# A change to a kernel

A Trainium2 kernel in raw Bass. Each change is traced through the code before it is run; then its result is given, and at the end why.

## The inputs

From the reference program:

~~~python
D_MODEL = 1024
BATCH = 1
SEQ = 512
DEPTH = 1
DEC_BATCH = 8
DEC_SEQ = 4
PAST_LEN = 1024
PAGE_SIZE = 128
EPS = 1e-6
SSD_HEAD_DIM = 64
SSD_INNER = D_MODEL
SSD_HEADS = SSD_INNER // SSD_HEAD_DIM
SSD_GROUPS = 4
SSD_HPG = SSD_HEADS // SSD_GROUPS
SSD_STATE = 128
SSD_CONV = 4
SSD_CHUNK = 128
SSD_CONV_DIM = SSD_INNER + 2 * SSD_GROUPS * SSD_STATE
ATT_HEADS = 8
ATT_HEAD_DIM = 128
ATT_KV_HEADS = 2
ATT_GROUP = ATT_HEADS // ATT_KV_HEADS
IDX_HEADS = 8
IDX_DIM = 64
TOPK_MAX = 256
Q_BLOCK = 128
N_BUCKETS = 32
MAX_DISTANCE = 128
SC_WIDTH = D_MODEL
SC_KERNEL = 3
N_EXPERT_GROUPS = 4
EXPERTS_PER_GROUP = 8
N_EXPERTS = N_EXPERT_GROUPS * EXPERTS_PER_GROUP
EXPERT_FF = 256
TOP_K_EXPERTS = 2
N_IN = sum(IN_SIZES)
kernel_name = "hybrid_ssd_dsa_shortconv_hmoe_step"
F32 = jnp.float32
~~~

## The kernel

This version passes the check below. Parts that the changes do not touch are left out, as marked.

~~~python
from collections import defaultdict
from contextlib import ExitStack
import numpy as np
import concourse.bass as bass
from concourse import mybir
F32 = mybir.dt.float32
I32 = mybir.dt.int32
U32 = mybir.dt.uint32
ACT = mybir.ActivationFunctionType
ALU = mybir.AluOpType
AX = mybir.AxisListType.X
P = 128
D = 1024
DC = D // P
SEQ = 512
QT = SEQ // P
NB, NS = 8, 4
NEW = NB * NS
NT = SEQ + NEW
HALF = NT // 2
NSEQ = 1 + NB
# ... lines 22 to 26 left out
H_ATT, DH, KV = 8, 128, 2
# ... lines 28 to 33 left out
K_SSD, K_SC = 4, 3
# ... lines 35 to 40 left out
NP = NE // 2
# ... lines 42 to 127 left out
        self.eng, self.sem, self.counts = eng, sem, counts
# ... lines 129 to 135 left out
    def at(self, start, *dims, parts=P, base=0):
        n = int(np.prod(dims))
        assert start + n <= self.size, (start, dims, self.size)
        v = self.t[base:base + parts, start:start + n]
        if len(dims) == 2:
            v = v.rearrange("p (a b) -> p a b", b=dims[1])
        if len(dims) == 3:
            v = v.rearrange("p (a b c) -> p a b c", b=dims[1], c=dims[2])
        return v
def build(nc, ins, outs):
    ctx = ExitStack()
    with ctx:
        in_use = []
        def sem(name):
            in_use.append(nc.alloc_semaphore(name=name))
            return in_use[-1]
# ... lines 152 to 159 left out
        A = Arena(ctx.enter_context(nc.sbuf_tensor("arena", [P, size], F32)), size)
# ... lines 161 to 168 left out
        def param(name, parts=P):
            at, w = PARAM_AT[name]
            return A.at(a_param + at, w, parts=parts)
        mods = A.at(take(48 * NSEQ), 48, NSEQ)
# ... lines 173 to 183 left out
        xT = A.at(a_x, DC, NT)
# ... lines 185 to 205 left out
        psum = ctx.enter_context(nc.psum_tensor("psum", [P, 8, 512], F32))
        pair = [psum[:, 2 * i:2 * i + 2, 0:HALF] for i in range(4)]
        QUARTERS = tuple((NEW * j, NEW) for j in range(4))
        QUARTER = NT // 4
# ... lines 210 to 283 left out
        def weight_sum(dve, n, sums, k, link, order=(0, 1)):
# ... lines 285 to 370 left out
        with nc.Block() as block:
            @block.sync
            def _(sp):
                first_params, first_consts = PARAM_AT["norm2"][0], CONST_AT["upto"][0]
                sp.dma_start(A.at(a_param, first_params), ins["params"][:, 0:first_params]).then_inc(s_par, 16)
                for n in range(4):
                    load_tile(sp, n)
                sp.dma_start(A.at(a_const, first_consts), ins["consts"][:, 0:first_consts]).then_inc(s_in, 16)
                for n in range(4, RING):
                    load_tile(sp, n)
                sp.dma_start(xT, ins["x"]).then_inc(s_x, 16)
                load_tiles(sp, RING, T_KI + 3)
                sp.dma_start(A.at(a_const + first_consts, CONST_W - first_consts),
                             ins["consts"][:, first_consts:CONST_W]).then_inc(s_in, 16)
                sp.dma_start(A.at(a_param + first_params, PARAM_W - first_params),
                             ins["params"][:, first_params:PARAM_W]).then_inc(s_in, 16)
                load_tiles(sp, T_KI + 3, T_KI + RING)
            @block.scalar
            def _(act):
# ... lines 390 to 392 left out
                def rows_out(g):
                    act.wait_ge(w_used, 4 * g + 4)
                    act.activation(mrow1[:, g * 512:g * 512 + 512], psum[:, ROWS_BANK[g], :],
                                   ACT.Copy).then_inc(s_mrow1, 1)
# ... lines 397 to 401 left out
                for c in range(DC):
                    act.activation(sqT[:, c, :], xT[:, c, :], ACT.Square).then_inc(s_sq, 1)
                act.wait_ge(s_ss, 1)
                act.activation(rstd, psum[:, 0, 0:QUARTER], ACT.Sqrt, bias=eps_col[:, 0:1],
                               scale=1.0 / D).then_inc(s_std, 1)
                rows_out(2)
                for c in range(DC):
# ... lines 409 to 412 left out
                    act.activation(hT[:, c, 0:SEQ], sqT[:, c, 0:SEQ], ACT.Identity,
                                   bias=mods[:, c, 0:1], scale=gain[:, 0, c, 0:1]).then_inc(s_h, 1)
            @block.tensor
            def _(pe):
                pe.wait_ge(s_csilu, 1)
                pe.wait_ge(s_pad, 1)
                def turn_rows(g):
                    pe.wait_ge(s_mrow1, g + 1)
                    for n in range(4 * g, 4 * g + 4):
                        mm = pe.matmul(psum[:, TURN_BANK[g], n * NSEQ:(n + 1) * NSEQ],
                                       lhsT=mrow1[:, n * P:n * P + P],
                                       rhs=const("stack")[:, 0:NSEQ], start=True, stop=True)
                    return mm
# ... lines 426 to 438 left out
                turn_rows(1).then_inc(s_modps, 1)
# ... lines 440 to 446 left out
                turn_rows(2).then_inc(s_modps, 1)
# ... lines 448 to 460 left out
                turn_rows(3).then_inc(s_modps, 1)
                first_tile(1, DC).then_inc(w_used, 1)
            @block.vector
            def _(dve):
                link = link_of(dve, v_link1)
                dve.memset(c_silu[:, :, NSEQ:32], 0.0).then_inc(s_pad, 1)
# ... lines 467 to 477 left out
                def x_normed(c):
                    dve.tensor_tensor(quarters(sqT[:, c, :]), quarters(xT[:, c, :]),
                                      psum[:, 0:4, 0:QUARTER], ALU.mult).then_inc(s_xn, 1)
# ... lines 481 to 504 left out
            def _(sp):
                sp.dma_start(page_tab[:], ins["page_table"]).then_inc(s_pt, 16)
                load_tiles(sp, T_KI + RING, T_Q)
                sp.wait_ge(s_ev2, 1)
                write(sp, outs["ki"], kiT[0:D_IDX, :])
                load_tiles(sp, T_Q, T_Z + RING)
                sp.wait_ge(s_took2, 7 * 3)
                write(sp, outs["k"], kT)
                sp.wait_ge(s_ev2, 4)
                write(sp, outs["v"][:, 0:4, :], v_tok[:, 0:4, :])
                write(sp, outs["v"][0:NEW, 4, :], v_tok[0:NEW, 4, :])
            @block.gpsimd
            def _(pool):
                pool.wait_ge(s_pt, 16)
                for a in range(2):
                  with pool.Fori(0, NB // 2) as b:
                    of_seq = [pool.value_load(page_tab[0:1, bass.ds(b * PAGES + (a * (NB // 2) * PAGES + j), 1)],
                                              min_val=0, max_val=POOL - 1) for j in range(PAGES)]
                    for j in range(PAGES):
                        pool.dma_start(
                            kidx[64 * a:64 * a + 64, bass.ds(b, 1), j * PAGE:(j + 1) * PAGE].rearrange(
                                "p a n -> p (a n)"),
                            ins["pages_i"][bass.ds(of_seq[j], 1)].rearrange("a p n -> (a p) n"),
                        ).then_inc(s_kidx, 16)
# ... lines 529 to 607 left out
            def _(act):
# ... lines 609 to 631 left out
                for k, (qt, h) in enumerate(IDX_UNITS):
# ... lines 633 to 636 left out
                    act.activation(rb[:, k % 2, 0:w], psum[:, 4 + k % 4, 0:w], ACT.Relu,
                                   scale=relu_scale).then_inc(s_relu, 1)
# ... lines 639 to 771 left out
            def _(sp):
                load_tiles(sp, T_Z + RING, T_SHORT + RING)
                sp.wait_ge(s_cgst, 8)
                write(sp, outs["sc_conv"], sc_state)
            @block.gpsimd
            def _(pool):
                sum_link = link_of(pool, s_wsum3)
                pool.wait_ge(s_in, 16 * 3)
                def fill_rows(lo, hi):
                    for m in range(lo, hi):
                        pool.memset(xb[:, m, 0:3], 0.0)
                        last = pool.tensor_copy(
                            seq_new(xb[:, m, :], SEG_P, SEG_S, 0, 3),
                            param("conv_prev").rearrange("p (m b k) -> p m b k", b=NB, k=3)[:, m])
# ... lines 786 to 793 left out
                def prefix(m):
                    pool.tensor_copy(seq_new(cg[:, m % 2, :], SSEG_P, SSEG_S, 0, 2),
                                     param("sc_prev").rearrange("p (m b k) -> p m b k", b=NB, k=2)[:, m]
# ... lines 797 to 833 left out
            def _(pe):
# ... lines 835 to 870 left out
                def modulation_turn(g):
                    pe.wait_ge(s_mrow, g + 1)
                    for q in range(4):
                        mm = pe.matmul(psum[:, 7, q * NSEQ:(q + 1) * NSEQ], lhsT=mrow[:, q * P:q * P + P],
                                       rhs=const("stack")[:, 0:NSEQ], start=True, stop=True)
# ... lines 876 to 952 left out
            def _(act):
                def first_out(w):
# ... lines 955 to 958 left out
                    act.activation(parts_of(w)[0], bank3(w, 0), ACT.Copy).then_inc(s_first3, 1)
                def block_out(w):
                    act.wait_ge(s_prod3, 6 * w + 5)
                    row = rows_of(w)[0]
                    if w >= Z_FIRST:
                        if w == Z_FIRST + 2:
                            act.wait_ge(s_out, FIRST_OUTS)
                        act.activation(row[:, 0:HALF], bank3(w, 0), ACT.Copy).then_inc(s_first3, 1)
                    elif w < XB_FIRST:
# ... lines 968 to 972 left out
                        act.activation(row[:, 0:HALF], bank3(w, 0), ACT.Copy).then_inc(s_first3, 1)
                    else:
                        act.activation(row[:, 3:3 + HALF], bank3(w, 0), ACT.Copy).then_inc(s_first3, 1)
                def queries_spread():
                    act.wait_ge(s_qz0, 1)
                    for b in range(NB):
                        for kv in range(KV):
                            last = act.activation(
                                qz[:, kv, b, 16 * kv:16 * kv + 16].rearrange("p (g t) -> p g t", t=NS),
                                qT[:, GRP * kv:GRP * kv + GRP, SEQ + NS * b:SEQ + NS * b + NS], ACT.Copy,
                                scale=DH ** -0.5)
                    last.then_inc(s_qz, 1)
                def conv_first(j):
# ... lines 986 to 991 left out
                    act.activation(cacc[:, j % 2, :], xb[:, m, 0:LX], ACT.Identity,
                                   bias=param("conv_b")[:, m:m + 1],
                                   scale=param("conv_w").rearrange("p (m k) -> p m k", k=K_SSD)[:, m, 0:1]
# ... lines 995 to 999 left out
                for u in range(N_MAIN + 1):
# ... lines 1001 to 1003 left out
                    if u in (1, 2, 4):
# ... lines 1005 to 1009 left out
                        for a in range(2):
                            act.activation(rs[:, 2 * (kc % 2) + a, 0:w], psum[:, 4 + 2 * (kc > 0) + a, 0:w], ACT.Relu,
                                           scale=relu_scale).then_inc(s_srelu, 1)
                    k = u - A0
                    if 3 <= k < NU + 3:
                        qt, h = A_UNITS[k - 3]
                        act.wait_ge(s_pv, k - 2)
                        act.activation(qT[:, h, qt * P:qt * P + P], psum[:, 6, 0:P], ACT.Copy).then_inc(s_o, 1)
                    if 2 <= k < NU + 2:
# ... lines 1019 to 1022 left out
                        act.activation(pt4[:, 0:w], psum[:, 5, 0:w], ACT.Copy).then_inc(s_ptout, 1)
                    if u % 6 == 0 and u:
# ... lines 1025 to 1028 left out
                        act.activation(mrow, psum[:, 7, :], ACT.Copy).then_inc(s_mrow, 1)
                    if u % 2 == 0 and u < 2 * N_SEVEN:
                        first_out(u // 2)
                    if 1 <= k <= NU:
                        w = (A_UNITS[k - 1][0] + 1) * P
                        act.wait_ge(s_esum, k)
                        act.activation(sp4[:, (k - 1) % 3, 0:w], sp4[:, (k - 1) % 3, 0:w], ACT.Copy,
                                       scale=esum[:, k - 1:k]).then_inc(s_prob, 1)
# ... lines 1037 to 1060 left out
            def _(dve):
# ... lines 1062 to 1090 left out
                def conv(j):
                    m = XB_ROWS[j]
                    dve.wait_ge(s_conv0, j + 1)
                    w = param("conv_w").rearrange("p (m k) -> p m k", k=K_SSD)[:, m, :]
# ... lines 1095 to 1101 left out
                def short(m):
# ... lines 1103 to 1111 left out
                    w = param("sc_w").rearrange("p (m k) -> p m k", k=K_SC)[:, m, :]
# ... lines 1113 to 1121 left out
                def modulation_out(g):
                    dve.wait_ge(s_mturn, g + 1)
                    at = T_KI + 4 * g
                    dve.tensor_tensor(
                        mods[:, at:at + 4, :], psum[:, 7, 0:4 * NSEQ].rearrange("p (m n) -> p m n", n=NSEQ),
                        param("ada_b")[:, at:at + 4].unsqueeze(2).to_broadcast([P, 4, NSEQ]),
# ... lines 1128 to 1261 left out
            def _(sp):
                sp.wait_ge(s_scd, 8)
                sp.wait_ge(w_used, pair_done(N_SEVEN - 2))
                pages_in(sp, 0)
                sp.wait_ge(s_out, outs_written[0])
            @block.gpsimd
            def _(pool):
                first = [page_numbers(pool, k, 0, 0) for k in range(2)]
                pool.wait_ge(s_scd, 8)
                for k in range(2):
                    pool.wait_ge(w_used, pair_done(N_SEVEN - 2 + k))
                    eight_pages(pool, k, 0, 0, first[k], s_kvs[k] if k else s_kv0)
                pages_in(pool, 1)
# ... lines 1275 to 1373 left out
            def _(act):
# ... lines 1375 to 1392 left out
                for a in range(2):
# ... lines 1394 to 1400 left out
                    if a == 0:
                        act.wait_ge(s_v6, 1)
                        act.activation(sp_e, sp_e, ACT.Exp).then_inc(a_link5, 1)
                        act.activation(a_neg, param("a_log"), ACT.Exp)
                        act.wait_ge(a_link5, 1)
                        act.activation(sp_e, sp_e, ACT.Ln, bias=1.0).then_inc(s_e6, 1)
                    else:
                        act.wait_ge(s_small6, 1)
                        act.activation(dte, psum[:, 3, 80:160].rearrange("p (a b) -> p a b", b=H_SSD), ACT.Exp)
                        act.activation(cs5, psum[:, 3, 0:80].rearrange("p (a b) -> p a b", b=H_SSD), ACT.Copy)
                        act.activation(cs_rows, psum[:, 4, 0:P], ACT.Copy).then_inc(s_csout, 1)
# ... lines 1412 to 1415 left out
                    act.activation(pts[:, 0:4, :], psum[:, 3, :].rearrange("p (j n) -> p j n", n=P), ACT.Copy)
                    act.activation(pts[:, 4:8, :], psum[:, 4, :].rearrange("p (j n) -> p j n", n=P), ACT.Copy)
                    act.activation(ptn, psum[0:NEW, 6, 2 * P:3 * P], ACT.Copy).then_inc(s_stout, 1)
# ... lines 1419 to 1421 left out
                    act.activation(o5, psum[:, 6, 0:256], ACT.Copy).then_inc(s_o5, 1)
                    sigmoid(8 * a + 7)
                    act.wait_ge(s_ot, a + 1)
                    for b4 in range(4):
                        at = SEQ + NS * (4 * a + b4)
                        for kv in range(KV):
                            row = 256 + kv * P + 32 * b4 + 16 * kv
                            last = act.activation(
                                qT[:, GRP * kv:GRP * kv + GRP, at:at + NS],
                                psum[:, 6, row:row + 16].rearrange("p (g t) -> p g t", t=NS), ACT.Copy)
# ... lines 1432 to 1435 left out
            def _(dve):
# ... lines 1437 to 1439 left out
                link(dve.tensor_tensor(dt5, small[:, :, 0:H_SSD],
                                       param("dt_bias").unsqueeze(1).to_broadcast([P, 5, H_SSD]), ALU.add))
# ... lines 1442 to 1574 left out
        b2seq = A.at(a_const + CONST_AT["rel_cols"][0], 36, parts=NSEQ)
        seq_sel = A.at(a_const + CONST_AT["rel_cols"][0] + 36, NEW, parts=NSEQ)
        b2 = param("c").rearrange("p (a b) -> p a b", b=36)
        assert PARAM_AT["c"][1] == 72
        router = param("router").rearrange("p (c n) -> p c n", n=36)
# ... lines 1580 to 1587 left out
        with nc.Block() as block:
            @block.gpsimd
            def _(pool):
# ... lines 1591 to 1601 left out
                pool.tensor_copy(seq_sel.rearrange("p (b t) -> p b t", t=NS),
                                 const("ident", NSEQ)[:, 1:NSEQ].unsqueeze(2).to_broadcast([NSEQ, NB, NS])
# ... lines 1604 to 1644 left out
            def _(act):
                def early_out(k, func=ACT.Copy):
# ... lines 1647 to 1652 left out
                for k, (i, g) in enumerate(C_UNITS):
# ... lines 1654 to 1666 left out
                    if g == 0:
                        act.wait_ge(s_t6b, i + 1)
                        act.activation(btok, psum[:, 0, :], ACT.Copy).then_inc(s_btok, 1)
# ... lines 1670 to 1679 left out
                for a in range(2):
                    act.activation(bm7[:, a, :], psum[:, 3, :], ACT.Copy,
                                   scale=const("quarter_seq")[:, a:a + 1]).then_inc(s_bm, 1)
# ... lines 1683 to 1693 left out
                for a, bank in enumerate((4, 6)):
                    last = act.activation(ysb7[:, 512 * a:512 * a + 512], psum[:, bank, :], ACT.Copy)
# ... lines 1696 to 1867 left out
            def _(dve):
# ... lines 1869 to 1922 left out
                def post(k):
# ... lines 1924 to 1926 left out
                    for j in range(2):
                        m = 2 * g + j
                        x_ = xb[:, m, i * P:i * P + P]
                        dve.scalar_tensor_tensor(x_, x_, param("d_skip")[:, m:m + 1],
# ... lines 1931 to 1954 left out
            def _(pool):
                pool.wait_ge(s_gp, 8)
                pool.wait_ge(s_new, NEW_CARRIED)
                pool.wait_ge(s_dec, 1)
                for a, gp in ROUNDS7:
                    for j in (2, 3):
                        st = part_of(a, gp, j).rearrange("p (h n) -> p h n", n=P_SSD)
                        pool.tensor_tensor(st, st, decays_of(a, gp, j), ALU.mult).then_inc(s_stdec, 1)
            @block.vector
            def _(dve):
# ... lines 1965 to 1975 left out
                link(dve.tensor_tensor(yn, xn[:, 0:8, :], param("d_skip").unsqueeze(2).to_broadcast(
# ... lines 1977 to 2010 left out
            def _(sp):
                for b in range(NB):
                    sp.wait_ge(s_sud, 8 * (b // 4) + 4 + b % 4 + 1)
                    write(sp, outs["ssm_s"][:, b * D:(b + 1) * D], states[:, b, :])
            @block.sync
            def _(sp):
                sp.wait_ge(s_gy, 1)
                sp.dma_start(merged, short_dram.rearrange("m p n -> p m n")).then_inc(s_shin, 16)
                sp.wait_ge(s_out, outs_written[0])
                load_tiles(sp, T_MERGE + 2 * RING, T_END)
            @block.scalar
            def _(act):
                def sigmoid(e):
                    act.wait_ge(w_used, T_MERGE + 2 * (EARLY + e) + 2)
                    act.activation(halves(sg8[:, e % 2, :]), pairs_of(e)[1], ACT.Sigmoid).then_inc(s_sig, 1)
                act.wait_ge(s_b2ps, 1)
                act.activation(b2seq, psum[0:NSEQ, 2, 0:36], ACT.Copy).then_inc(s_b2seq, 1)
                act.wait_ge(s_ss8, 1)
                act.wait_ge(s_new, NEW_OFF)
                act.activation(rs8, psum[:, 0:2, 0:NT // 2], ACT.Sqrt, bias=eps_col[:, 0:1],
                               scale=1.0 / 256).then_inc(s_std8, 1)
                act.wait_ge(s_b2ps, 2)
                act.activation(b2[:, 0, :], psum[:, 3, 0:36], ACT.Copy)
                act.activation(b2[0:NEW, 1, :], psum[0:NEW, 3, 64:100], ACT.Copy).then_inc(s_b2, 1)
                for e in range(LATE):
                    sigmoid(e)
                for w in range(0, N_SEVEN, 2):
                    act.wait_ge(s_took, 7 * w + 7)
                    act.activation(sgw, sgw, ACT.Sigmoid).then_inc(s_sigw, 1)
            @block.tensor
            def _(pe):
                def shift_by_sequence():
                    for c in range(DC):
                        mm = pe.matmul(psum[0:NSEQ, 2, 0:36], lhsT=mods[:, 24 + c, :], rhs=router[:, c, :],
                                       start=(c == 0), stop=(c == DC - 1))
                    mm.then_inc(s_b2ps, 1)
                def shift_logits():
                    pe.wait_ge(s_b2seq, 1)
                    pe.wait_ge(s_ad7, 2)
                    pe.matmul(psum[:, 3, 0:36], lhsT=const("ident", NSEQ)[:, 0:1].to_broadcast([NSEQ, P]), rhs=b2seq,
# ... lines 2051 to 2054 left out
                def group_sums():
                    for m in range(8):
                        g = m // 2
                        pe.wait_ge(s_sq8, m + 1)
                        for q in range(4):
                            mm = pe.matmul(psum[32 * q:32 * q + 32, g // 2, (g % 2) * QUARTER:(g % 2 + 1) * QUARTER],
                                           lhsT=const("ones")[:, 0:32], rhs=sq8[m][:, q * QUARTER:(q + 1) * QUARTER],
                                           start=(m % 2 == 0), stop=(m % 2 == 1))
                    mm.then_inc(s_ss8, 1)
                def spread_rstd(r):
# ... lines 2065 to 2069 left out
                    for q in range(4):
                        lo = 32 * q
                        mm = pe.matmul(psum[:, q, 0:2 * QUARTER],
# ... lines 2073 to 2122 left out
            def _(dve):
# ... lines 2124 to 2150 left out
                def normed(r):
                    dve.wait_ge(s_sp8, r + 1)
                    for m in range(4 * r, 4 * r + 4):
                        g = m // 2 % 2
                        dve.scalar_tensor_tensor(in_quarters(zT[:, m, :]), in_quarters(zT[:, m, :]),
                                                 param("ssm_norm")[:, m:m + 1],
                                                 psum[:, 0:4, g * QUARTER:(g + 1) * QUARTER],
# ... lines 2158 to 2198 left out
            def per_seq(cols):
                return cols[:, 1:NSEQ].unsqueeze(2).to_broadcast([P, NB, NS])
            (s_onehot, s_idx, s_gath, s_scat, s_rows, s_xps, s_xsb, s_gu, s_act, s_silu12, s_aps,
             s_asb) = (sem(n) for n in (
                "slot_onehot", "gather_index", "rows_gathered", "rows_scattered", "rows_cleared", "x_turned", "x_out", "gate_up", "act_ready", "silu_ready", "act_turned", "act_out"))
            s_tabi, s_rankdown = sem("table_index"), sem("ranks_lowered")
# ... lines 2205 to 2211 stand in the diff
            a_more = size - 2 * W_BLK
            blk = [A.at(at, W_BLK) for at in (
                *(a_q + W_BLK * i for i in range(4)), a_more, a_more + W_BLK, *(a_w + W_BLK * i for i in range(4)),
                a_ring + W_BLK, a_ring + 2 * W_BLK, a_ring, a_ring + 3 * W_BLK,
                a_w - 192 - 2 * W_BLK, a_w - 192 - W_BLK, a_h, a_h + W_BLK,
                a_w - 224 - 3 * W_BLK, a_w + 4 * W_BLK)]
# ... lines 2218 to 2249 left out
            xg_all = A.at(a_e, XG, D)
            xg = [xg_all[:, i, :] for i in range(XG)]
            xgT = A.at(a_e + 2048, DC * P)
            yst = A.at(a_e + 3072, D)
# ... lines 2254 to 2258 left out
            assert a_e + 7680 + 2 * NP == a_w - 192 - 2 * W_BLK and a_e + 5632 == a_w - 224 - 3 * W_BLK
            (s_sq11, s_ss11, s_std11, s_xs, s_xs7, s_xn, s_acc, s_hs11, s_rt, s_rl, s_ge, s_gi, s_pe2,
             s_pe2o) = (sem(n) for n in (
                "squares2", "square_sums2", "std2", "scaled_x", "scaled_x7", "scaled_new", "squares_added", "h2_sample",
# ... lines 2263 to 2272 left out
            assert a_e == a_free and a_free + 10 * NT <= a_xb and a_w + 8 * D == a_sums
            a_r11 = a_w + 8 * D
# ... lines 2275 to 2294 left out
            assert a_r11 == a_w + 4 * W_BLK and a_r11 + W_BLK <= a_r + 1520
# ... lines 2296 to 2309 left out
            assert 3 * P <= 2 * DC * NSEQ + DC * 32 and a_r + 2240 + 2 * NR * CAP <= a_more
# ... lines 2311 to 2318 left out
            def keep_busy(pe, bank, *widths):
                for n in widths:
                    pe.matmul(psum[:, bank, 0:n], lhsT=const("ident"), rhs=xT[:, 0, 0:n], start=True, stop=True)
            @block.sync
            def _(sp):
                sp.dma_start(xT, ins["x"]).then_inc(s_x10, 16)
# ... lines 2325 to 2358 left out
            def _(dve):
# ... lines 2360 to 2362 left out
                def residual(m, src):
                    gate, dst, new = mods[:, 16 + m, :], xT[:, m, 0:SEQ], xT[:, m, SEQ:NT]
                    dve.scalar_tensor_tensor(dst, src[:, 0:SEQ], gate[:, 0:1], dst, ALU.mult, ALU.add)
                    link(dve.tensor_tensor(by_seq(tmp), by_seq(src[:, SEQ:NT]), per_seq(gate), ALU.mult))
                    link(dve.tensor_tensor(new, new, tmp, ALU.add))
                    dve.sem_inc(s_res, 1)
                def scaled_new(a, b):
                    dve.tensor_tensor(new11[:, a:b].rearrange("p c (b t) -> p c b t", t=NS),
                                      xT[:, a:b, SEQ:NT].rearrange("p c (b t) -> p c b t", t=NS),
                                      gain[:, 1, a:b, 1:NSEQ].unsqueeze(3).to_broadcast([P, b - a, NB, NS]),
# ... lines 2373 to 2377 left out
                for v in range(4):
                    n = T_O + 2 * v
                    for k in range(7):
# ... lines 2381 to 2391 left out
                        if k >= 5:
                            if v == 0 and k == 5:
                                dve.wait_ge(s_x10, 16)
                            residual(2 * v + k - 5, tm10[:, 6 - k, :])
                dve.tensor_scalar(hT[:, 7, 0:SEQ], xT[:, 7, 0:SEQ], gain[:, 1, 7, 0:1], None,
# ... lines 2397 to 2404 left out
            def _(act):
                act.activation(small[:, 0, 0:1], eps_col[:, 0:1], ACT.Sqrt)
                for c in range(DC):
# ... lines 2408 to 2410 left out
                    act.activation(sq11[:, c % 4, :], xT[:, c, :], ACT.Square).then_inc(s_sq11, 1)
                    if c < DC - 1:
                        act.activation(hT[:, c, 0:SEQ], xT[:, c, 0:SEQ], ACT.Identity,
                                       scale=gain[:, 1, c, 0:1]).then_inc(s_xs, 1)
                act.wait_ge(s_ss11, 1)
                for out, src in ((std11, psum[:, 1, 0:P]), (std_new, psum[:, 2, 0:NEW])):
                    act.activation(out, src, ACT.Sqrt, bias=eps_col[:, 0:1], scale=1.0 / D).then_inc(s_std11, 1)
                act.wait_ge(s_rl0, 1)
                act.activation(lgT[0:36, 0:256], psum[0:36, 0, 0:256], ACT.Copy).then_inc(s_lgt, 1)
                def rows_out(i):
# ... lines 2421 to 2426 left out
                    if i < 4:
                        act.activation(out, src, ACT.Identity, scale=rcol[:, i:i + 1]).then_inc(s_row_sb, 1)
                    else:
                        act.activation(out, src, ACT.Copy).then_inc(s_row_sb, 1)
# ... lines 2431 to 2445 left out
            def _(pe):
# ... lines 2447 to 2476 left out
                def turn_rows(i):
                    m = P if i < 4 else NEW
                    if i >= 2:
                        pe.wait_ge(s_row_sb, i - 1)
                    if i == 4:
                        pe.wait_ge(s_hs11, 2)
                    b = 4 - 4 * (i % 2)
                    for c in range(DC):
                        mm = pe.transpose(psum[0:m, b + c // 4, (c % 4) * P:(c % 4) * P + P],
                                          hT[:, c, i * P:i * P + m], const("ident"))
                    mm.then_inc(s_row_ps, 1)
                for i in range(NR):
                    turn_rows(i)
# ... lines 2490 to 2551 left out
            def _(pool):
                for c in range(1, DC - 2):
                    pool.wait_ge(s_sq11, c + 1)
                    if c > 1:
                        pool.wait_ge(s_acc, c - 1)
                    pool.tensor_tensor(acc11, acc11 if c > 1 else sq11[:, 0, :], sq11[:, c % 4, :],
                                       ALU.add).then_inc(s_acc, 1)
                pool.wait_ge(s_res, DC)
                pool.wait_ge(s_sqsum, 1)
                pool.tensor_tensor(dshift, mods[:, 24:32, 1:NSEQ], mods[:, 24:32, 0:1].to_broadcast([P, DC, NB]),
                                   ALU.subtract).then_inc(p_link11, 1)
                pool.memset(xg_all, 0.0).then_inc(s_rows, 1)
                pool.wait_ge(s_rnew, 1)
                pool.wait_ge(s_rl0, 1)
                pool.tensor_tensor(new11, new11, std_new.unsqueeze(1).to_broadcast([P, DC, NEW]),
                                   ALU.mult).then_inc(s_hs11, 1)
                pool.wait_ge(s_hs11, 1)
                pool.wait_ge(p_link11, 1)
                by_token = new11.rearrange("p c (b t) -> p c b t", t=NS)
                pool.tensor_tensor(by_token, by_token, dshift.unsqueeze(3).to_broadcast([P, DC, NB, NS]),
                                   ALU.add).then_inc(s_hs11, 1)
            def last_pair(pe, half, a, b):
                for c in range(a, b):
                    pe.matmul(psum[:, 4 * half + c // 2, c % 2 * 256:c % 2 * 256 + 256],
                              lhsT=yst[:, c * P:c * P + P], rhs=slot_tok[:, 256 * half:256 * half + 256],
# ... lines 2577 to 2581 left out
            def _(sp):
# ... lines 2583 to 2598 left out
                with sp.Fori(0, trips) as r:
                    for at in range(BLOCKS):
# ... lines 2601 to 2603 left out
                            sp.wait_ge(s_room, 2)
                        if at in (10, 11):
                            sp.wait_ge(w_used, T_O + 2 * (at - 8))
                        if at == 12:
                            sp.wait_ge(w_used, T_END)
# ... lines 2609 to 2614 stand in the diff
                        block_in(r, at)
            @block.gpsimd
            def _(pool):
                pool.sem_inc(s_round, 1)
                pool.sem_inc(s_xps, XG)
                last_token, last_row = pool.to_reg(NT - 1), pool.to_reg(2 * NT - 1)
# ... lines 2621 to 2623 left out
                with pool.Fori(0, n_rounds) as r:
                    pool.wait_ge(s_rows, 1)
                    for p in range(NP + LAG - 1):
                        k = p % XG
                        if p == LAG:
                            pool.wait_ge(s_yo, r * NP + 1)
                            pool.sem_inc(s_passed, 1)
                            pool.indirect_dma_start(
                                out=y_rows, out_offset=bass.IndirectOffsetOnAxis(tab_last, 0),
                                in_=yst, in_offset=None,
                                bounds_check=last_row, oob_is_err=False).then_inc(s_scat, 16)
                        if p < NP:
# ... lines 2636 to 2640 left out
                            pool.indirect_dma_start(
                                out=xg[k], out_offset=None, in_=h2_rows,
                                in_offset=bass.IndirectOffsetOnAxis(gat_i[:, p:p + 1], 0),
                                bounds_check=last_token, oob_is_err=False).then_inc(gath[k], 16)
                        if p >= LAG:
                            pool.wait_ge(s_yo, r * NP + (p - LAG + 2))
# ... lines 2647 to 2655 stand in the diff
            def _(pe):
                def turn_x(r, p):
                    pe.wait_ge(gath[p % XG], r * (16 * NP // XG) + (p // XG * 16 + 16))
                    pe.wait_ge(s_xsb, r * NP + (p + 1))
                    for c in range(DC):
                        mm = pe.transpose(psum[:, c // 4, (c % 4) * P:(c % 4) * P + P],
                                          xg[p % XG][:, c * P:c * P + P], const("ident"))
# ... lines 2663 to 2752 left out
            def _(act):
                with act.Fori(0, rounds(act)) as r:
                    for p in range(NP):
                        k = p % 2
                        act.wait_ge(s_gu, r * (4 * NP) + (4 * p + 4 + LEAD))
                        act.activation(sil[:, k, :], psum[:, 2 + k, 0:FF], ACT.Silu).then_inc(s_silu12, 1)
                        act.wait_ge(s_aps, r * NP + (p + 1))
                        act.activation(actT[:, k, :], psum[:, 6, 0:2 * P], ACT.Copy).then_inc(s_asb, 1)
            @block.vector
            def _(dve):
                def mix(r, p):
                    k = p % 2
                    dve.wait_ge(s_silu12, r * NP + (p + 1))
                    dve.tensor_tensor(actb[:, k, :], sil[:, k, :], psum[:, 2 + k, FF:2 * FF],
# ... lines 2767 to 2780 stand in the diff
                                          ALU.mult).then_inc(out, 1)
                def one_hot_slots():
                    for k in range(2):
                        dve.tensor_tensor(slot_of[:, NR * k:NR * k + NR], const("iota").unsqueeze(1).to_broadcast([P, NR, CAP]),
                                          rank[:, NR * k:NR * k + NR].unsqueeze(2).to_broadcast([P, NR, CAP]),
                                          ALU.is_equal).then_inc(s_onehot, 1)
                def x_out(r, p):
                    dve.wait_ge(s_xps, r * NP + (p + XG + 1))
                    dve.tensor_tensor(xgT.rearrange("p (c n) -> p c n", n=P),
                                      psum[:, 0:2, :].rearrange("p a (c n) -> p (a c) n", n=P),
                                      mods[:, 24:32, 0:1].to_broadcast([P, DC, P]), ALU.add).then_inc(s_xsb, 1)
# ... lines 2792 to 2844 left out
                with dve.Fori(0, rounds(dve)) as r:
# ... lines 2846 to 2865 left out
                            one_hot_slots()
                    last_y_out(r)
                    dve.wait_ge(s_round, r + 2)
                    places(r + 2)
# ... lines 2870 to 2884 stand in the diff
                lo, n, _ = PART[h]
                return ap[:, lo:lo + 4 * n].rearrange("p (q n) -> p q n", q=4)
            def turned(c, i):
                if i == 4:
# ... lines 2889 to 2892 left out
            def _(sp):
                sp.wait_ge(s_scattered, 1)
                for i in LOADED:
                    m = P if i < 4 else NEW
                    sp.dma_start(yr[0:m, i, :], y_rows[2 * i * P:2 * i * P + 2 * m, :].rearrange(
# ... lines 2898 to 2905 stand in the diff
            def _(pe):
                def part_sums(h, c):
# ... lines 2908 to 2914 stand in the diff
                    if c == DC - 1:
                        mm.then_inc(s_pe13, 1)
                def part_spread(h):
                    _, n, at = PART[h]
# ... lines 2919 to 2922 left out
                                       rhs=rq13[32 * q:32 * q + 32, at:at + n], start=True, stop=True)
                    mm.then_inc(s_pe13, 1)
                def last_pair_new():
                    for c in range(DC):
# ... lines 2927 to 2933 stand in the diff
                                       start=False, stop=(i % 2 == 1 or i == 4), is_transpose=True,
                                       skip_group_check=True)
                        if i == 3 and c % 2:
                            mm.then_inc(s_pe13, 1)
# ... lines 2938 to 2962 stand in the diff
                    act.activation(rq13[:, at:at + n], psum[:, SUMS[h], 0:n], ACT.Sqrt, bias=eps_col[:, 0:1],
                                   scale=1.0 / D).then_inc(s_std13, 1)
# ... lines 2965 to 2978 stand in the diff
                def rows_added(i):
                    m = P if i < 4 else NEW
                    dve.wait_ge(s_yrs[i], 16)
                    a, b = yr[0:m, i, 0:D], yr[0:m, i, D:2 * D]
# ... lines 2983 to 3024 stand in the diff
              w_o, router_group_w, router_expert_w, exp_w_gate, exp_w_up, exp_w_down, final_norm_w):
    f = lambda a: np.asarray(a)
    def cols(v):
        v = f(v)
# ... lines 3029 to 3059 left out
    part = {
        "ada_b": cols(f(ada_b)[0]), "norm1": cols(f(norm1_w)[0]), "norm2": cols(f(norm2_w)[0]),
        "final": cols(final_norm_w),
# ... lines 3063 to 3115 left out
~~~

## The check

Each version is built for the chip and then run in the instruction-level simulator with its race detector on. The run must end, and the outputs must be finite and agree with the reference within bounds. A version can fail by a data race, a semaphore race, a deadlock, NaN or inf, wrong values, a read of memory that it has not written, or a refusal by the build. The simulator fills memory that was never written with NaN and refuses most reads of bytes that still belong to an earlier tile.

## Change 1, to the kernel above

~~~diff
--- before.py
+++ after.py
@@ -2205,7 +2205,7 @@
             s_wtab, v_link12 = sem("weights_out"), v_link6
             s_dn, s_yo, s_gath1, s_scat1, s_passed = (sem(n) for n in (
                 "down_ready", "y_staged", "rows_gathered1", "rows_scattered1", "dma_may_start"))
-            XG, LAG = 2, 3
+            XG, LAG, SCATS = 2, 3, 16 * (NP - 1)
             gath = (s_gath, s_gath1)
             a_w = a_xb + DC * NT + 2 * D
             W_BLK = 2 * D
@@ -2609,6 +2609,8 @@
                         if at == 16:
                             for k in range(3):
                                 sp.wait_ge(s_h2w[k], 16)
+                        if at == 17:
+                            sp.wait_ge(gath[0], 16)
                         if at == 19:
                             sp.wait_ge(s_pickw, 1)
                             sp.reg_load(trips, all_counted)
@@ -2647,9 +2649,11 @@
                             pool.sem_inc(s_passed, 1)
                             pool.indirect_dma_start(
                                 out=y_rows, out_offset=bass.IndirectOffsetOnAxis(tab_i[:, p - LAG:p - LAG + 1], 0),
-                                in_=yst, in_offset=None,
-                                bounds_check=last_row, oob_is_err=False).then_inc(s_scat, 16)
-                    pool.wait_ge(s_scat, r * (16 * NP) + 16 * NP)
+                                in_=xg[0] if p - LAG == NP - 2 else yst, in_offset=None,
+                                bounds_check=last_row, oob_is_err=False).then_inc(
+                                    s_scat1 if p - LAG == NP - 2 else s_scat, 16)
+                    pool.wait_ge(s_scat, r * SCATS + SCATS)
+                    pool.wait_ge(s_scat1, r * 16 + 16)
                     pool.sem_inc(s_round, 1)
                 pool.sem_inc(s_scattered, 1)
             @block.tensor
@@ -2767,14 +2771,16 @@
                                       ALU.mult).then_inc(s_act, 1)
                 def y_out(r, p):
                     dve.wait_ge(s_dn, r * (2 * NP) + (2 * p + 2 + LEAD))
-                    dve.wait_ge(s_scat, r * (16 * NP) + (p + 1) * 16)
+                    if p < NP - 2:
+                        dve.wait_ge(s_scat, r * SCATS + (p + 1) * 16)
+                    out = yst if p < NP - 2 else xg[0]
                     if p == 1:
                         dve.tensor_copy(tab_last, tab_i[:, NP - 1:NP])
-                    dve.tensor_scalar(yst.rearrange("p (a n) -> p a n", n=512), psum[:, 4:6, :],
+                    dve.tensor_scalar(out.rearrange("p (a n) -> p a n", n=512), psum[:, 4:6, :],
                                       wtab[:, p:p + 1], None, ALU.mult).then_inc(s_yo, 1)
                 def last_y_out(r):
                     p = NP - 1
-                    dve.wait_ge(s_scat, r * (16 * NP) + 16 * NP)
+                    dve.wait_ge(s_scat, r * SCATS + SCATS)
                     for h, out in ((0, s_yhalf), (1, s_yo)):
                         dve.wait_ge(s_dn, r * (2 * NP) + (2 * p + 1 + h + LEAD))
                         dve.tensor_scalar(yst[:, 512 * h:512 * h + 512], psum[:, 4 + h, :], wtab[:, p:p + 1], None,
@@ -2870,15 +2876,21 @@
                     weights(r + 2)
             s_yc, s_pe13, s_yres, s_sq13, s_std13, s_y13, s_r13 = (sem(n) for n in (
                 "y_rows_added", "tail_products_done", "y_residual", "squares3", "std3", "y_ready", "rstd3_ready"))
+            s_pool13, s_y13p = sem("pool_steps_of_tail"), sem("y_ready_of_pool")
+            YRES = {(0, c): c + 1 + (c >= 2) for c in range(DC)} | {(1, c): DC + 2 + c for c in range(DC)}
+            NEW_GATED = 3
             PE13_SUMS, PE13_SPREAD = (7, 9), (8, 10)
+            POOLS = (range(0, 4), range(6, DC))
+            STORED = ((0, 4, 2, 6), (0, 6, 2, 4))
             v_link13 = v_link6
             s_yrs = [sem(f"y_rows_loaded{i}") for i in range(NR)]
             yr = A.at(a_q, NR, 2 * D)
             sq13 = A.at(a_w, DC, NT)
             rq13 = A.at(a_w + DC * NT, QUARTER)
             tmp13 = A.at(a_w + DC * NT + QUARTER, DC, NEW)
-            LOADED = (0, 4, 1, 2, 3)
-            ADDED = (0, 4, 1, 2, 3)
+            rs13 = A.at(a_w + DC * NT + QUARTER + DC * NEW, 544)
+            LOADED = (0, 1, 4, 2, 3)
+            ADDED = (0, 1, 4, 2)
             PART = ((0, 64, 0), (256, 72, 64))
             SUMS = (1, 4)
             def part_quarters(ap, h):
@@ -2898,8 +2910,12 @@
                         "(p w) n -> p (w n)", w=2)).then_inc(s_yrs[i], 16)
                 for h in range(2):
                     lo, hi = PART[h][0], PART[h][0] + 4 * PART[h][1]
-                    for c in range(0, DC, 2):
-                        sp.wait_ge(s_y13, DC * h + c + 2)
+                    for c in STORED[h]:
+                        if c in POOLS[h]:
+                            sp.wait_ge(s_y13p, len(POOLS[0]) * h + POOLS[h].index(c) + 2)
+                        else:
+                            mine = [k for k in range(DC) if k not in POOLS[h]]
+                            sp.wait_ge(s_y13, (DC - len(POOLS[0])) * h + mine.index(c) + 2)
                         write(sp, outs["y"][:, c:c + 2, lo:hi], sq13[:, c:c + 2, lo:hi])
                 sp.wait_ge(s_out, outs_written[0])
             @block.tensor
@@ -2908,7 +2924,7 @@
                     lo, n, at = PART[h]
                     pe.wait_ge(s_sq13, DC * h + c + 1)
                     if c == 0:
-                        pe.wait_ge(s_yres, DC + 1 + 2 if h else 1 + 4)
+                        pe.wait_ge(s_yres, YRES[h, 1 + 2 * (1 - h)])
                     for q in range(4):
                         mm = pe.matmul(psum[32 * q:32 * q + 32, SUMS[h], 0:n], lhsT=const("ones")[:, 0:32],
                                        rhs=sq13[:, c, lo + q * n:lo + q * n + n], start=(c == 0), stop=(c == DC - 1))
@@ -2927,7 +2943,10 @@
                         pe.matmul(turned(c, 4), lhsT=yst[:, c * P:c * P + P], rhs=slot_tok[:, SEQ:NT],
                                   start=(c == 0), stop=False, skip_group_check=True)
                 def turn_rows(i):
-                    pe.wait_ge(s_yc, 1 + ADDED.index(i))
+                    if i == 3:
+                        pe.wait_ge(s_pool13, 1)
+                    else:
+                        pe.wait_ge(s_yc, 1 + ADDED.index(i))
                     m = P if i < 4 else NEW
                     for c in range(DC):
                         mm = pe.matmul(turned(c, i), lhsT=yr[0:m, i, c * P:c * P + P], rhs=const("ident", m)[:, 0:m],
@@ -2938,25 +2957,39 @@
                     if i in (1, 4):
                         mm.then_inc(s_pe13, 1)
                 last_pair(pe, 0, 4, DC)
+                turn_rows(0)
                 last_pair_new()
-                turn_rows(0)
+                turn_rows(1)
                 turn_rows(4)
-                turn_rows(1)
                 last_pair(pe, 1, 0, 4)
                 last_pair(pe, 1, 6, DC)
-                pe.wait_ge(s_yres, 1)
+                pe.wait_ge(s_yres, NEW_GATED)
                 last_pair(pe, 1, 4, 6)
                 turn_rows(2)
                 turn_rows(3)
                 for c in range(DC):
                     part_sums(0, c)
                 for c in range(DC):
-                    if c == 4:
+                    if c == 2:
                         part_spread(0)
                     part_sums(1, c)
                 part_spread(1)
+            xs13 = A.at(a_w + DC * NT + QUARTER + DC * NEW + NT, 4 * 256 + 2 * 288)
+            def scaled_x(h, c):
+                at, n = POOLS[h].index(c), 4 * PART[h][1]
+                return xs13[:, 1024 * h + n * at:1024 * h + n * at + n]
+            def spread_of(h):
+                lo, n, _ = PART[h]
+                return rs13[:, lo:lo + 4 * n].rearrange("p (q n) -> p q n", q=4)
             @block.scalar
             def _(act):
+                def scaled(h, chunks):
+                    for c in chunks:
+                        act.activation(scaled_x(h, c), xT[:, c, PART[h][0]:PART[h][0] + 4 * PART[h][1]], ACT.Identity,
+                                       scale=param("final")[:, c:c + 1])
+                def spread_out(h):
+                    act.wait_ge(s_pe13, PE13_SPREAD[h])
+                    act.activation(spread_of(h), psum[:, 4 * h:4 * h + 4, 0:PART[h][1]], ACT.Copy).then_inc(s_std13, 1)
                 def root(h):
                     _, n, at = PART[h]
                     act.wait_ge(s_pe13, PE13_SUMS[h])
@@ -2965,14 +2998,20 @@
                 act.wait_ge(s_scattered, 1)
                 act.activation(rq13[:, 0:1], eps_col[:, 0:1], ACT.Sqrt)
                 for c in range(DC):
-                    act.wait_ge(s_yres, 1 + c + 1)
+                    act.wait_ge(s_yres, YRES[0, c])
                     act.activation(sq13[:, c, 0:256], xT[:, c, 0:256], ACT.Square).then_inc(s_sq13, 1)
+                scaled(0, POOLS[0][:3])
+                root(0)
+                scaled(0, POOLS[0][3:])
+                act.wait_ge(s_pool13, 2)
                 for c in range(DC):
-                    if c == 2:
-                        root(0)
-                    act.wait_ge(s_yres, DC + 1 + c + 1)
+                    if c == 4:
+                        spread_out(0)
+                    act.wait_ge(s_yres, YRES[1, c])
                     act.activation(sq13[:, c, 256:NT], xT[:, c, 256:NT], ACT.Square).then_inc(s_sq13, 1)
                 root(1)
+                scaled(1, POOLS[1])
+                spread_out(1)
             @block.vector
             def _(dve):
                 link = link_of(dve, v_link13)
@@ -2983,42 +3022,53 @@
                     dve.tensor_tensor(a, a, b, ALU.add).then_inc(s_yc, 1)
                 def residual(half, a, b):
                     for c in range(a, b):
-                        dve.wait_ge(s_pe13, 2 if half == 0 else 3 + c // 2)
+                        dve.wait_ge(s_pe13, 1 if half == 0 else 3 + c // 2)
                         dst = xT[:, c, 256 * half:256 * half + 256]
                         src = psum[:, 4 * half + c // 2, c % 2 * 256:c % 2 * 256 + 256]
                         dve.scalar_tensor_tensor(dst, src, mods[:, 40 + c, 0:1], dst, ALU.mult,
                                                  ALU.add).then_inc(s_yres, 1)
                 def inverse(h):
                     _, n, at = PART[h]
-                    dve.wait_ge(s_std13, h + 1)
+                    dve.wait_ge(s_std13, 2 * h + 1)
                     dve.reciprocal(rq13[:, at:at + n], rq13[:, at:at + n]).then_inc(s_r13, 1)
                 def final(h, a, b):
-                    _, n, at = PART[h]
-                    dve.wait_ge(s_pe13, PE13_SPREAD[h])
+                    dve.wait_ge(s_std13, 2 * h + 2)
                     for c in range(a, b):
-                        dve.scalar_tensor_tensor(part_quarters(sq13[:, c, :], h), part_quarters(xT[:, c, :], h),
-                                                 param("final")[:, c:c + 1], psum[:, 4 * h:4 * h + 4, 0:n],
-                                                 ALU.mult, ALU.mult).then_inc(s_y13, 1)
+                        if c not in POOLS[h]:
+                            dve.scalar_tensor_tensor(part_quarters(sq13[:, c, :], h), part_quarters(xT[:, c, :], h),
+                                                     param("final")[:, c:c + 1], psum[:, 4 * h:4 * h + 4, 0:PART[h][1]],
+                                                     ALU.mult, ALU.mult).then_inc(s_y13, 1)
                 rows_added(0)
+                rows_added(1)
                 rows_added(4)
-                rows_added(1)
-                dve.wait_ge(s_pe13, 1)
+                residual(0, 0, 2)
+                rows_added(2)
+                dve.wait_ge(s_pe13, 2)
                 by_token = lambda a: a.rearrange("p c (b t) -> p c b t", t=NS)
-                link(dve.tensor_tensor(
+                dve.tensor_tensor(
                     by_token(tmp13), psum[:, 6, 0:DC * NEW].rearrange("p (c b t) -> p c b t", b=NB, t=NS),
-                    mods[:, 40:48, 1:NSEQ].unsqueeze(3).to_broadcast([P, DC, NB, NS]), ALU.mult))
-                dve.tensor_tensor(xT[:, :, SEQ:NT], xT[:, :, SEQ:NT], tmp13, ALU.add).then_inc(s_yres, 1)
-                rows_added(2)
-                residual(0, 0, 3)
-                rows_added(3)
-                residual(0, 3, DC)
-                residual(1, 0, 5)
+                    mods[:, 40:48, 1:NSEQ].unsqueeze(3).to_broadcast([P, DC, NB, NS]), ALU.mult).then_inc(s_yres, 1)
+                residual(0, 2, DC)
+                residual(1, 0, 4)
                 inverse(0)
-                residual(1, 5, DC)
-                final(0, 0, 5)
+                residual(1, 4, DC)
+                final(0, 4, 6)
                 inverse(1)
-                final(0, 5, DC)
+                final(0, 6, DC)
                 final(1, 0, DC)
+            @block.gpsimd
+            def _(pool):
+                pool.wait_ge(s_yrs[3], 16)
+                a, b = yr[:, 3, 0:D], yr[:, 3, D:2 * D]
+                pool.tensor_tensor(a, a, b, ALU.add).then_inc(s_pool13, 1)
+                pool.wait_ge(s_yres, NEW_GATED)
+                pool.tensor_tensor(xT[:, :, SEQ:NT], xT[:, :, SEQ:NT], tmp13, ALU.add).then_inc(s_pool13, 1)
+                for h in range(2):
+                    pool.wait_ge(s_std13, 2 * h + 2)
+                    for c in POOLS[h]:
+                        pool.tensor_tensor(part_quarters(sq13[:, c, :], h),
+                                           scaled_x(h, c).rearrange("p (q n) -> p q n", q=4), spread_of(h),
+                                           ALU.mult).then_inc(s_y13p, 1)
 def inputs_of(x_prompt, x_sample, c_prompt, c_sample, cache_k, cache_v, cache_kidx, state_ssm, state_ssm_conv,
               state_sc_conv, page_table, ada_w, ada_b, norm1_w, norm2_w, w_in, ssm_conv_w, ssm_conv_b,
               ssm_dt_bias, ssm_a_log, ssm_d, ssm_norm_w, sc_conv_w, rel_bias, w_out_ssm, w_out_att, w_out_sc,
~~~

### Trace

**Step 1. Hunks in order.**
- Names: `SCATS = 16 * (NP - 1)`.
- Sync loop: at block 17 a new wait, `gath[0]` ≥ 16.
- Pool loop: the scatter of pair NP-2 reads `xg[0]` and increments `s_scat1`; the round's end waits on both semaphores.
- `y_out`, `last_y_out`: pair NP-2 is written to `xg[0]` with no `s_scat` wait; the others count by SCATS.
- Tail names: `s_pool13`, `s_y13p`, `YRES`, `POOLS`, `STORED`, `rs13`; new orders `LOADED`, `ADDED`.
- Tail sync: stores are split between `s_y13` and `s_y13p`.
- Tail PE: turns in order 0, 1, 4, 2, 3; turn 3 waits on `s_pool13`; the first spread moves to c == 2.
- Tail ACT: `scaled` into `xs13`, `spread_out` into `rs13`, a wait on `s_pool13`.
- Tail DVE: reordered; rows 3, the new-token add and some final chunks go to GpSimd.
- Tail GpSimd: a new function.

**Step 2. Scatter counts.** NE equals 32 experts if it follows the reference, so NP = 16 and SCATS = 240. Pool's `p` runs 0 to 17. At p = 3 it scatters `tab_last` (needs `s_yo` ≥ 16r+1), then pair 0 (needs 16r+2). At p = 16 it scatters pair 13, at p = 17 pair 14. `s_scat` therefore gets `tab_last` plus pairs 0..13, which is 15 DMAs, 240 per round. `s_scat1` gets one, 16 per round. `y_out(0)` waits 240r+16, `y_out(13)` waits 240r+224 (pair 12 landed), and `last_y_out` waits 240r+240 (pair 13 landed, so `yst` is free). The round's end asks 240r+240 and 16r+16. All are reachable. The scheme needs `s_yo` to be 1 before the loop; that increment is not printed, but the change leaves the `s_yo` arithmetic alone.

**Step 3. Is `xg[0]` free when `y_out(14)` writes it?** 14 % XG = 0, so gather 14 filled it and `turn_x(14)` read it. `y_out` still waits `s_dn` for pair 14's down products, which follow that turn through `xgT`. No gather with p ≥ 16 exists. The next round's gather into `xg[0]` follows `pool.wait_ge(s_scat1, r * 16 + 16)` on the same engine. Out-of-bounds rows may later keep old y values instead of old x values; these are finite, and their slots scatter out of bounds too. Pair 15, which feeds `last_pair`, uses `xg[1]` and `yst`.

**Step 4. Can scatters 13 and 14 conflict in DRAM?** `y_out(14)` no longer waits for scatter 13, so both may be in flight on `y_rows`. The Trainium skill says DMAs through the same engine are unordered, so only disjoint rows make this safe. The tail reads `2 * i * P` rows in pairs and bounds them by 2*NT-1, so each token has two rows, one per chosen expert, and one slot owns one row. Separate semaphores avoid the shared-count hazard. A conservative detector treating the whole tensor as written would object; nothing printed shows that.

**Step 5. Does the block 17 wait hang?** Gather 0 follows `s_rows` and index work. Block 19 already waits `s_pickw`, so sync was already tied to the routing. Pool lines before gather 0 are partly left out; no printed line makes it need blocks 17 to 19. In later trips the threshold 16 is already met, and gather 2 reuses `xg[0]` only after its turn.

**Step 6. Space.** `rs13` starts at a_w + 4352 + 136 + 256 = 4744 and ends at 5288; `xs13` runs 5288 to 6888. Blocks 6 to 9 own a_w to a_w + 8192, so no persistent table lies there. ACT writes `xs13` after `s_yres` 9, which DVE reaches behind `s_pe13` from PE, queued after all expert matmuls. The weights are consumed by then.

**Step 7. DVE counts.** `s_yc`: rows 0, 1, 4, 2 give 1, 2, 3, 4, matching `ADDED`. `s_yres`: residual(0,0..1) gives 1, 2; `tmp13` gives 3; residual(0,2..7) gives 4..9; residual(1,·) gives 10..17. `YRES[0,c]` is 1, 2, 4..9 and `YRES[1,c]` is 10..17. NEW_GATED = 3 agrees.

**Step 8. PE counts.** `s_pe13`: turn 1 → 1, turn 4 → 2, turn 3 → 3..6, sums(0) → 7, spread(0) → 8, sums(1) → 9, spread(1) → 10. Residual(0) waits 1: rows 0 and 1 are both in. The `tmp13` multiply waits 2. Residual(1,7) waits 6. Bank 6 is rewritten by `last_pair(pe, 1, 4, 6)` only after `s_yres` ≥ 3. Sums(0) in bank 1 waits `YRES[0,3]` = 5, when chunks 2 and 3 are read. Sums(1) in bank 4 waits `YRES[1,1]` = 11.

**Step 9. ACT and the cycle question.** `s_std13`: root(0) 1, spread_out(0) 2, root(1) 3, spread_out(1) 4. `inverse` waits 1 and 3, `final` and pool 2 and 4. Could spread(0) at c == 2 block? PE needs squares (1,0) and (1,1), which ACT makes before c == 4. The spread needs inverse(0), after residual(1,0..3), which wait 3 and 4 from turn 3. Turn 3's own wait needs only `s_yrs[3]` and pool's first add; ahead of it in PE's queue stand the waits for `s_yres` 3 and, in turn 2, `s_yc` 4, which DVE makes before residual(1,0..3). ACT's `s_pool13` ≥ 2 needs `s_yres` 3. No cycle is found; the spread's own wait line is left out.

**Step 10. New-token columns.** Pool writes `xT[:, :, SEQ:NT]`; ACT squares them only after `s_pool13` ≥ 2, and DVE's final(1) follows `s_std13` ≥ 4 from ACT. Residual(1) covers columns 256..511, disjoint from pool's.

**Step 11. Shared PSUM reads.** ACT copies banks 0..3, then DVE's final(0) waits its increment, so the two readers do not collide. Banks 4..7 go alike with 4. root(1) reads bank 4 while final(0) may read 0..3: different banks. GpSimd reads only `rs13` and `xs13` in SBUF.

**Step 12. Are the `scaled` writes covered, having no increment?** They precede `spread_out` on ACT, which the Trainium skill describes as strict FIFO, and that later activation carries the increment pool awaits. Pool's overwrite of `sq13` follows `s_pe13` 8 or 10, past the sums' reads.

**Step 13. Stores.** For h=0, `s_y13p` 2 and 4, `s_y13` 2 and 4. For h=1, `s_y13` 6, `s_y13p` 6, `s_y13` 8 and 10. DVE makes 4+6 and pool 4+2 increments, and each threshold names the last chunk of its stored pair.

**Step 14. Weighing.** No certain fault is found. The riskiest new access is scatter 14 in flight beside scatter 13 on `y_rows`, closed by distinct rows and the end waits on `s_scat` and `s_scat1`; residual risk lies in left-out waits. The forecast is a pass.

Verdict before the run: it passes the check (chance of passing: 80 in 100).

### Result

The version passed the check. It also gave the right result on a Trainium2 chip.

## Why change 1 passed

A near version deadlocked:

~~~text
DeadlockException: Deadlock detected!
simulate(): machine quiescent with 68 timeline(s) still parked — deadlock:
  core 0 I-12774: parked on SemWait { wait: SyncWait { sync_type: semaphore, id: 249, ant_name: Some("y_ready_of_pool"), wait_mode: sem_ge_imm, wait_value: Some(2), wait_reg: None }, receive_overhead_ns: 0 }
  core 0 I-12911: parked on SemWait { wait: SyncWait { sync_type: semaphore, id: 244, ant_name: Some("squares3"), wait_mode: sem_ge_imm, wait_value: Some(11), wait_reg: None }, receive_overhead_ns: 29 }
[cut]
~~~

From that version to this one (the hunks that bear on the fault; 3 others are left out):

~~~diff
--- before.py
+++ after.py
@@ -2967,5 +2971,5 @@
                     part_sums(0, c)
                 for c in range(DC):
-                    if c == 3:
+                    if c == 2:
                         part_spread(0)
                     part_sums(1, c)
@@ -3002,5 +3006,5 @@
                 act.wait_ge(s_pool13, 2)
                 for c in range(DC):
-                    if c == 2:
+                    if c == 4:
                         spread_out(0)
                     act.wait_ge(s_yres, YRES[1, c])
~~~

The place where the tail could most easily have broken is the meeting of ScalarE and TensorE at `spread_out(0)`. ScalarE waits there on `s_pe13` ≥ 8, which only `part_spread(0)` supplies. In its queue TensorE runs `part_sums(1, c)` for each earlier c first, and `pe.wait_ge(s_sq13, DC * h + c + 1)` makes those need squares (1, c).

So the c at which TensorE spreads must not exceed the c at which ScalarE stops for the spread. The lines `if c == 2:` before `part_spread(0)` and `if c == 4:` before `spread_out(0)` give 2 against 4. TensorE needs `s_sq13` at most 10, and ScalarE reaches 12 before it stops.

The near version had 3 against 2. ScalarE stopped at 8 + 2 = 10 squares, while TensorE, before its spread, reached `part_sums(1, 2)` and waited for 8 + 2 + 1 = 11. The message shows that wait, `squares3` at 11. The parked `y_ready_of_pool` wait at 2 is likely the first store, starved because GpSimd awaits `s_std13` ≥ 2. The rule comes from the code's in-order queues and waits; the message confirms it.

Three other hunks differ and are not shown; the two waits in the printed part of the message name no scatter semaphore.

The trace in hindsight. The forecast was right. Step 9 decided it: it found that, of the squares of h = 1, TensorE needs only (1,0) and (1,1) before the spread, "which ACT makes before c == 4". Two side remarks are false, without effect on the forecast. Step 4 says that the tail's reads are bounded by 2*NT-1, but that bound is the scatters' `bounds_check=last_row`. Step 11 says that GpSimd reads only `rs13` and `xs13`, but its first two adds also read `yr`, `xT` and `tmp13`, which are in SBUF too. Step 14 ranked the `y_rows` scatters as the riskiest access, while the near version broke at the spread that step 9 had already closed. Step 2 took NE = 32 from the reference and an unseen first `s_yo` increment; steps 4 and 5 rested partly on unprinted routing lines, and step 9 on the spread's unseen wait. The pass settles these doubts, scatter 14 beside scatter 13 included, for the simulator run; the chip run gave the right result as well.

To carry over. When two engines' loops exchange both data and a mid-loop result, as the squares and the spread do here, compare the index at which one engine produces the result with the index at which the other stops for it, counting the semaphore values needed before each.
